# A change to a kernel

A Trainium2 kernel in Tile for eight cores. Each change is traced through the code before it is run; then its result is given, and at the end why.

## The inputs

From the reference program:

~~~python
D_MODEL = 1024
BATCH = 1
SEQ = 1024
DEPTH = 1
N_MIXERS = 4
HEAD_DIM = 64
N_Q_HEADS = D_MODEL // HEAD_DIM
N_KV_HEADS = 4
GQA_GROUP = N_Q_HEADS // N_KV_HEADS
ATTN_Q_DIM = N_Q_HEADS * HEAD_DIM
ATTN_KV_DIM = N_KV_HEADS * HEAD_DIM
ATTN_IN_DIM = ATTN_Q_DIM + 2 * ATTN_KV_DIM
SWA_WINDOW = 128
SWA_BLOCK = 128
MOBA_BLOCK = 256
MOBA_TOP_K = 3
MOBA_Q_CHUNK = 64
GLA_HEADS = 4
GLA_KEY_DIM = D_MODEL // (2 * GLA_HEADS)
GLA_VAL_DIM = D_MODEL // GLA_HEADS
GLA_GATE_RANK = 16
GLA_GATE_TEMP = 16.0
GLA_IN_DIM = 2 * GLA_HEADS * GLA_KEY_DIM + 2 * GLA_HEADS * GLA_VAL_DIM + GLA_GATE_RANK
HGRN_EXPAND = 128
HGRN_HEADS = D_MODEL // HGRN_EXPAND
HGRN_KEY_DIM = HGRN_EXPAND
HGRN_VAL_DIM = D_MODEL // HGRN_HEADS
HGRN_IN_DIM = 4 * D_MODEL
LIN_CHUNK = 64
D_FF = ((8 * D_MODEL + 3 * 256 - 1) // (3 * 256)) * 256
RMS_EPS = 1e-6
kernel_name = 'hybrid_swa_moba_gla_hgrn2_trunk'
_drawn_inputs = setup_float32
def setup_float32(seed: int = 0) -> dict:
    key = jax.random.key(0)
    ks = jax.random.split(key, 20)
    n_a, n_b, n_c, n_d = [(DEPTH - kind + N_MIXERS - 1) // N_MIXERS for kind in range(N_MIXERS)]
    def normal(k, shape):
        return jax.random.normal(k, shape, jnp.float32)
    def dense(k, shape, fan_in):
        return normal(k, shape) * (fan_in ** -0.5)
    def gain(k, shape):
        return 1.0 + 0.02 * normal(k, shape)
    return {
        'x': normal(ks[0], (BATCH, SEQ, D_MODEL)),
        'norm_mix': gain(ks[1], (DEPTH, D_MODEL)),
        'norm_ffn': gain(ks[2], (DEPTH, D_MODEL)),
        'swa_w_in': dense(ks[3], (n_a, D_MODEL, ATTN_IN_DIM), D_MODEL),
        'swa_sinks': 0.5 * normal(ks[4], (n_a, N_Q_HEADS)),
        'swa_w_out': dense(ks[5], (n_a, ATTN_Q_DIM, D_MODEL), ATTN_Q_DIM),
        'moba_w_in': dense(ks[6], (n_b, D_MODEL, ATTN_IN_DIM), D_MODEL),
        'moba_w_out': dense(ks[7], (n_b, ATTN_Q_DIM, D_MODEL), ATTN_Q_DIM),
        'gla_w_in': dense(ks[8], (n_c, D_MODEL, GLA_IN_DIM), D_MODEL),
        'gla_w_decay_up': dense(ks[9], (n_c, GLA_GATE_RANK, GLA_HEADS * GLA_KEY_DIM), GLA_GATE_RANK),
        'gla_b_decay': 0.1 * normal(ks[10], (n_c, GLA_HEADS * GLA_KEY_DIM)),
        'gla_out_norm': gain(ks[11], (n_c, GLA_VAL_DIM)),
        'gla_w_out': dense(ks[12], (n_c, GLA_HEADS * GLA_VAL_DIM, D_MODEL), GLA_HEADS * GLA_VAL_DIM),
        'hgrn_w_in': dense(ks[13], (n_d, D_MODEL, HGRN_IN_DIM), D_MODEL),
        'hgrn_lb_logits': 0.5 * normal(ks[14], (DEPTH, HGRN_HEADS * HGRN_KEY_DIM)),
        'hgrn_out_norm': gain(ks[15], (n_d, HGRN_VAL_DIM)),
        'hgrn_w_out': dense(ks[16], (n_d, HGRN_HEADS * HGRN_VAL_DIM, D_MODEL), HGRN_HEADS * HGRN_VAL_DIM),
        'ffn_w_gate_up': dense(ks[17], (DEPTH, D_MODEL, 2 * D_FF), D_MODEL),
        'ffn_w_down': dense(ks[18], (DEPTH, D_FF, D_MODEL), D_FF),
        'final_norm': gain(ks[19], (D_MODEL,)),
    }
def setup_float32(seed=0):
    import zlib
    import numpy as np
    out = dict(_drawn_inputs(seed))
    spreads = {}
    factors = {'norm_mix': 5.393, 'norm_ffn': 3.905, 'final_norm': 22.731, 'swa_sinks': 33.859}
    for name, (base, spread) in spreads.items():
        noise = np.random.default_rng([zlib.crc32(name.encode()), seed]).standard_normal(out[name].shape)
        drawn = base * np.exp(spread * noise) if base else spread * noise
        out[name] = __import__('jax').numpy.asarray(drawn.astype(out[name].dtype))
    for name, factor in factors.items():
        out[name] = (out[name] * factor).astype(out[name].dtype)
    return out
def setup_inputs():
    return {k: jnp.asarray(v).astype(jnp.bfloat16) for k, v in setup_float32(0).items()}
~~~

## The kernel

This version passes the check below.

~~~python
import functools
import concourse.bass as bass
from concourse import mybir
from concourse.kernels.custom_comms.operand import DstId, remote_transfer
from concourse.libnrt import (
    TRN2_NUM_CORES_PER_NODE,
    PhysicalAddress,
    get_dma_mask_from_physical,
    logical_to_physical_core_id,
)
from concourse.masks import make_identity
NODE = TRN2_NUM_CORES_PER_NODE
BF = mybir.dt.bfloat16
F16 = mybir.dt.float16
F32 = mybir.dt.float32
ALU = mybir.AluOpType
ACTF = mybir.ActivationFunctionType
ENG = mybir.EngineType
N_CORES = 8
TOK = 128
D = 1024
KD = D // 128
N_HEADS = 16
FH = 1408
NF = FH // 128
EPS = 1e-6
BIG = 1.0e30
SLOPES = [2.0 ** (-8.0 * (h + 1) / N_HEADS) for h in range(N_HEADS)]
GROUPS = [(0, 4), (4, 8), (8, 11)]
def input_shard_spec():
    return {
        "x": (None, ("core_a", "core_b", "hbm"), None),
        "ffn_w_down": (None, "hbm", None),
    }
@functools.cache
def _phys(node_id_4):
    return [
        logical_to_physical_core_id(lg, node_id_4, trn_type="TRN2")
        for lg in range(NODE)
    ]
def _mask(src, dst):
    return get_dma_mask_from_physical(src, dst)
def _n(mask):
    return bin(mask).count("1")
class _Arm:
    def __init__(self, arm):
        self.rank = arm.logical % N_CORES
        ph = _phys(arm.node_id_4 & 1)
        base = arm.logical - self.rank
        self.ph = [ph[base + r] for r in range(N_CORES)]
    def mask(self, src, dst):
        return _mask(self.ph[src], self.ph[dst])
    def send(self, cc, sem, dst_rank, dst, src):
        pa = PhysicalAddress.from_phys(self.ph[dst_rank])
        cc.remote_dma_fused(
            [
                remote_transfer(
                    dst_ids=[DstId(rid=pa.rid, pnc=pa.pnc)],
                    dma_engine_mask=self.mask(self.rank, dst_rank),
                    remote_sem=sem.sem,
                    src=src,
                    dst=dst,
                )
            ]
        )
def kernel(tc, ins, outs):
    nc = tc.nc
    with (
        tc.sbuf_pool(name="const", bufs=1) as cp,
        tc.sbuf_pool(name="work", bufs=3) as wp,
        tc.psum_pool(name="ps", bufs=1) as ps,
    ):
        with tc.manual_schedule():
            _kernel(tc, nc, ins, outs, cp, wp, ps)
SCHEDULE = """
K0o:PE xt0:PE q0:PE ev0a:DVE ev0b:ACT K1o:PE tab:ACT qe0:DVE K0p:PE q1:PE ke0:DVE
ke1:DVE s0:PE qe1:ACT K1p:PE r0a:DVE s1:PE r0b:DVE ke2:ACT q2:PE r1a:DVE x0a:ACT
r1b:DVE x0b:ACT ke3:DVE s2:PE s3:PE qe2:ACT Voa:PE n0:DVE x1a:ACT d0:DVE r2a:DVE
Vob:PE x1b:ACT r2b:DVE Vpa:PE x2a:ACT r3a:DVE Vpb:PE x2b:ACT r3b:DVE T0:PE x3a:ACT
n1:DVE d1:DVE s4:PE n2:DVE e0:ACT ve:DVE s5:PE d2:POOL T1:PE x3b:ACT q3:PE r4a:DVE
e1:ACT r4b:DVE r5a:DVE x4a:ACT p0:PE qe3:DVE T2:PE x4b:ACT o0:DVE s6:PE r5b:DVE
x5a:ACT p1:PE n4:DVE n3:DVE w0:PE d3:DVE e2:ACT o1:DVE x5b:ACT T3:PE d4:DVE p2:PE
r6a:DVE e3:ACT w1:PE o2:DVE r6b:DVE x6a:ACT p3:PE n5:DVE T4:PE d5:DVE x6b:ACT s7:PE
o3:DVE T5:PE e4:ACT r7a:DVE w2:PE e5:ACT r7b:DVE p4:PE n6:DVE x7a:ACT d6:DVE w3:PE
o4:DVE x7b:ACT T6:PE p5:PE e6:ACT n7:DVE w4:PE d7:DVE o5:DVE T7:PE p6:PE e7:ACT
tab2:ACT w5:PE o6:DVE p7:PE w6:PE o7:DVE w7:PE
"""
def _kernel(tc, nc, ins, outs, cp, wp, ps):
    sync_dep = mybir.DependencyInfo(
        mybir.DependencyClass.Sync, mybir.DependencyReason.DATA
    )
    def bank(tag, shape, dt=F32):
        bufs = 2 if tag in ("s", "pT") else 1
        return ps.tile(shape, dt, tag=tag, name=tag, bufs=bufs)
    xp_sb = cp.tile([128, D], BF, name="xp_sb")
    h2p = cp.tile([128, KD, TOK], BF, name="h2p")
    prt = [cp.tile([128, 512], BF, name=f"prt{j}") for j in range(2)]
    fin = [cp.tile([128, D], BF, name=f"fin{r}") for r in range(1, N_CORES)]
    x_sb = cp.tile([128, D], BF, name="x_sb")
    nw = cp.tile([16, 128], BF, name="nw")
    sink_b = cp.tile([128, N_HEADS], BF, name="sink_b")
    wf = cp.tile([128, D], BF, name="wf")
    win = ins["swa_w_in"][0].rearrange("(k p) c -> p k c", p=128)
    wk = [cp.tile([128, 4, 256], BF, name=f"wk{j}") for j in range(2)]
    wv = cp.tile([128, KD, 256], BF, name="wv")
    wq = [cp.tile([128, KD, 256], BF, name=f"wq{i}") for i in range(4)]
    issued = []
    def load(out, in_, window=4, eng=None):
        d = (eng or nc.sync).dma_start(out=out, in_=in_)
        if len(issued) >= window and eng is None:
            tc.add_manual_dep(
                d.ins, issued[-window].ins.name, sync_dep, reason="window"
            )
        issued.append(d)
        return d
    load(x_sb[:], ins["x"][0])
    load(wk[0][:], win[:, 0:4, 1024:1280])
    load(wk[1][:], win[:, 4:8, 1024:1280])
    nc.sync.dma_start(
        out=nw[0:8, :], in_=ins["norm_mix"][0].rearrange("(k p) -> k p", p=128)
    )
    nc.sync.dma_start(
        out=nw[8:16, :], in_=ins["norm_ffn"][0].rearrange("(k p) -> k p", p=128)
    )
    load(wq[0][:, 0:4], win[:, 0:4, 0:256])
    nc.sync.dma_start(
        out=sink_b[:], in_=ins["swa_sinks"][0].partition_broadcast(128)
    )
    load(wq[0][:, 4:8], win[:, 4:8, 0:256])
    for i in range(1, 4):
        for j in range(2):
            k4 = slice(4 * j, 4 * j + 4)
            load(wq[i][:, k4], win[:, k4, 256 * i : 256 * i + 256])
        if i == 1:
            for j in range(2):
                k4 = slice(4 * j, 4 * j + 4)
                load(wv[:, k4], win[:, k4, 1280:1536])
    pid = nc.sync.partition_id()
    half = nc.sync.snap((pid % 2) * FH)
    wov = ins["swa_w_out"][0].rearrange("(k p) c -> p k c", p=128)
    wo = [cp.tile([128, 2, D], BF, name=f"wo{j}") for j in range(4)]
    for j in range(4):
        load(wo[j][:], wov[:, 2 * j : 2 * j + 2, :])
    gu = ins["ffn_w_gate_up"][0].rearrange("(k p) c -> p k c", p=128)
    wg, wu = [], []
    for gi, (a, b) in enumerate(GROUPS):
        n = (b - a) * 128
        tg = [cp.tile([128, 4, n], BF, name=f"wg{gi}_{j}") for j in range(2)]
        tu = [cp.tile([128, 4, n], BF, name=f"wu{gi}_{j}") for j in range(2)]
        for tl, base in ((tg, 0), (tu, 2 * FH)):
            for j in range(2):
                load(
                    tl[j][:],
                    gu[:, 4 * j : 4 * j + 4, bass.ds(half + base + a * 128, n)],
                    window=3,
                )
        wg.append(tg)
        wu.append(tu)
    wdv = ins["ffn_w_down"][0].rearrange("(k p) c -> p k c", p=128)
    wd = []
    for f in range(0, NF, 2):
        n = min(2, NF - f)
        t = cp.tile([128, n, D], BF, name=f"wd{f}")
        load(t[:], wdv[:, f : f + n, :], window=3)
        wd.append(t)
    load(wf[:], ins["final_norm"][:].partition_broadcast(128), window=3)
    dist = cp.tile([128, 256], F32, name="dist")
    nc.gpsimd.iota(
        dist[:],
        pattern=[[-1, 256]],
        base=128,
        channel_multiplier=1,
        allow_small_or_imprecise_dtypes=True,
    )
    junk = cp.tile([128, D], BF, name="junk")
    wrm = cp.tile([128, 512], BF, name="wrm")
    eps_c = cp.tile([128, 1], F32, name="eps_c")
    nc.vector.memset(eps_c[:], EPS)
    warm = cp.tile([128, 1], F32, name="warm")
    ones = cp.tile([128, 128], BF, name="ones")
    nc.vector.memset(ones[:], 1.0)
    def table(func):
        nc.scalar.activation(warm[:], eps_c[:], func)
    def rsqrt(out, sumsq, bias=None):
        nc.scalar.activation(
            out, sumsq, ACTF.Sqrt, scale=1.0 / D, bias=eps_c[:] if bias is None else bias
        )
        nc.vector.reciprocal(out, out)
    kT = cp.tile([128, 4, 2, 256], F16, name="kT", tag="t4k")
    table(ACTF.Sqrt)
    warm_ps = bank("o", [128, 512])
    def warm_pe(n):
        for _ in range(n):
            nc.tensor.matmul(
                warm_ps[:], wrm[:, 0:128], wrm[:], start=True, stop=True
            )
    ident = cp.tile([128, 128], BF, name="ident")
    ident_h = cp.tile([128, 128], F16, name="ident_h")
    own = dist[:, 128:256]
    nc.vector.tensor_scalar(ident[:], own, 0.0, None, ALU.is_equal)
    nc.vector.tensor_scalar(ident_h[:], own, 0.0, None, ALU.is_equal)
    for lo, pattern, mult, op in (
        (128, [[-1, 128]], 1, ALU.is_ge),
        (0, [[1, 128]], -1, ALU.is_gt),
    ):
        nc.gpsimd.affine_select(
            out=dist[:, lo : lo + 128],
            in_=dist[:, lo : lo + 128],
            pattern=pattern,
            compare_op=op,
            fill=BIG,
            base=0,
            channel_multiplier=mult,
        )
    for c in range(2):
        nc.gpsimd.memset(kT[64 * c : 64 * c + 64, :, 1 - c], 0.0)
    bias = cp.tile([128, N_HEADS, 257], F32, name="bias")
    for h in range(N_HEADS):
        if h == 8:
            nc.vector.memset(wrm[:], 0.0)
            warm_pe(2)
        if h % 3 == 2:
            nc.scalar.mul(bias[:, h, 0:256], dist[:], SLOPES[h])
        else:
            nc.vector.tensor_scalar(
                bias[:, h, 0:256], dist[:], SLOPES[h], None, ALU.mult
            )
    nc.vector.tensor_scalar(bias[:, :, 256], sink_b[:], -1.0, None, ALU.mult)
    nsink = cp.tile([128, N_HEADS], F32, name="nsink")
    nc.vector.tensor_scalar(nsink[:], sink_b[:], -1.0, None, ALU.mult)
    with tc.collective(
        replica_groups=[list(range(N_CORES))],
        shared_outs=[xp_sb[:], h2p[:], prt[0][:], prt[1][:]] + [f[:] for f in fin],
        sems=4 + N_CORES - 1,
    ) as cc:
        s_h2 = cc.sems[0]
        s_pr = cc.sems[1:3]
        s_x = cc.sems[3]
        s_fin = cc.sems[4:]
        def switch(engine):
            for arm in tc.SwitchCoreId([engine], n=4 * NODE):
                yield _Arm(arm)
        for a in switch(ENG.Pool):
            prv, nxt = (a.rank - 1) % N_CORES, (a.rank + 1) % N_CORES
            a.send(cc, s_x, nxt, xp_sb[:], x_sb[:])
            cc.wait_inc(s_x, _n(a.mask(prv, a.rank)), acquire=[xp_sb[:]])
        for a in switch(ENG.Pool):
            if a.rank == 0:
                nc.gpsimd.memset(bias[:, :, 0:128], BIG)
        x1_ps = [None, None]
        def residual():
            for j in range(2):
                x1_ps[j] = bank("xb" if j else "xa", [128, 4, TOK])
                for m in range(4):
                    c = (4 * j + m) * 128
                    nc.tensor.matmul(
                        x1_ps[j][:, m],
                        x_sb[:, c : c + 128],
                        ident[:],
                        start=(m == 0),
                        stop=False,
                        skip_group_check=True,
                    )
        nwT_ps = bank("q", [128, 16], BF)
        nc.tensor.transpose(nwT_ps[:], nw[:], ident[0:16, 0:16])
        nwT = cp.tile([128, 16], F32, name="nwT")
        ss = cp.tile([128, 3], F32, name="ss")
        rstd = cp.tile([128, 2], F32, name="rstd")
        xn = [cp.tile([128, D], F16, name=f"xn{b}", tag=f"t2k{b}") for b in range(2)]
        junk2 = cp.tile([128, 512], BF, name="junk2")
        def sumsq(src, c):
            nc.scalar.activation(
                junk[:, 0:512], src[:, 0:512], ACTF.Square, accum_out=ss[:, c : c + 1]
            )
            nc.vector.tensor_tensor_reduce(
                out=junk2[:],
                in0=src[:, 512:1024],
                in1=src[:, 512:1024],
                scale=1.0,
                scalar=0.0,
                op0=ALU.mult,
                op1=ALU.add,
                accum_out=ss[:, 2:3],
            )
            nc.vector.tensor_tensor(
                ss[:, c : c + 1], ss[:, c : c + 1], ss[:, 2:3], ALU.add
            )
        sumsq(x_sb, 1)
        rsqrt(rstd[:, 1:2], ss[:, 1:2])
        nc.vector.tensor_scalar(xn[1][:], x_sb[:], rstd[:, 1:2], None, ALU.mult)
        nc.vector.tensor_copy(nwT[:], nwT_ps[:])
        hT = cp.tile([128, KD, 256], F16, name="hT")
        def xtrans(b):
            t_ps = [
                bank(tag, [128, 4, TOK], F16) for tag in (("s", "s") if b else ("pT", "o"))
            ]
            for k in range(KD):
                nc.tensor.transpose(
                    t_ps[k // 4][:, k % 4],
                    xn[b][:, k * 128 : k * 128 + 128],
                    ident_h[:],
                )
            return t_ps
        def evac(b, t_ps, j):
            bs = slice(128 * b, 128 * b + 128)
            if j == 0:
                nc.vector.tensor_tensor(
                    hT[:, 0:4, bs],
                    t_ps[0][:],
                    nwT[:, 0:4].unsqueeze(2).to_broadcast([128, 4, TOK]),
                    ALU.mult,
                )
            else:
                for k in range(4, 8):
                    nc.scalar.mul(hT[:, k, bs], t_ps[1][:, k - 4], nwT[:, k : k + 1])
        residual()
        warm_pe(3)
        to = xtrans(1)
        warm_pe(2)
        evac(1, to, 0)
        evac(1, to, 1)
        sumsq(xp_sb, 0)
        rsqrt(rstd[:, 0:1], ss[:, 0:1])
        nc.vector.tensor_scalar(xn[0][:], xp_sb[:], rstd[:, 0:1], None, ALU.mult)
        v = cp.tile([128, 2, 256], F16, name="v")
        qT = cp.tile([128, 8, TOK], F16, name="qT")
        k_ps = [None, None]
        v_ps = []
        def kproj(P, b):
            if k_ps[P] is None:
                k_ps[P] = bank("pT", [128, 256])
            bs = slice(128 * b, 128 * b + 128)
            for k in range(KD):
                nc.tensor.matmul(
                    k_ps[P][:, bs],
                    wk[k // 4][:, k % 4, P * 128 : P * 128 + 128],
                    hT[:, k, bs],
                    start=(k == 0),
                    stop=(k == KD - 1),
                )
        def kevac(g, copy):
            P, e = divmod(g, 2)
            for c in range(2):
                copy(
                    kT[64 * c : 64 * c + 64, g, c], k_ps[P][64 * e : 64 * e + 64, :]
                )
        def vproj(b, ks):
            if not v_ps:
                v_ps.append(bank("o", [128, 2, 256]))
            for k in ks:
                nc.tensor.matmul(
                    v_ps[0][:, b],
                    hT[:, k, 128 * b : 128 * b + 128],
                    wv[:, k],
                    start=(k == 0),
                    stop=(k == KD - 1),
                )
        def vevac(copy):
            copy(v[:], v_ps[0][:])
        st_q = {}
        def qproj(i):
            q_ps = bank("q", [128, 2, TOK])
            for c in range(2):
                for k in range(KD):
                    nc.tensor.matmul(
                        q_ps[:, c],
                        wq[i][:, k, 128 * c : 128 * c + 128],
                        hT[:, k, 128:256],
                        start=(k == 0),
                        stop=(k == KD - 1),
                    )
            st_q[i] = q_ps
        def qevac(i, eng):
            o, q_ps = qT[:, 2 * i : 2 * i + 2], st_q.pop(i)
            if eng == "ACT":
                nc.scalar.mul(o, q_ps[:], -0.125)
            else:
                nc.vector.tensor_scalar(o, q_ps[:], -0.125, None, ALU.mult)
        ngm = cp.tile([128, N_HEADS], F32, name="ngm")
        den = cp.tile([128, N_HEADS], F32, name="den")
        oT = cp.tile([128, KD, TOK], F16, name="oT")
        st_s, st_p, st_r, st_d, st_tp, st_t, st_o = {}, {}, {}, {}, {}, {}, {}
        def scores(t):
            g = t // 2
            s_ps = bank("s", [128, 2, 256])
            for e in range(2):
                nc.tensor.matmul(
                    s_ps[:, e], qT[:, t], kT[:, g, e], start=True, stop=True
                )
            st_s[t] = s_ps
        def rowmax(t, e):
            h = 2 * t + e
            nc.vector.tensor_tensor_reduce(
                out=bias[:, h, 0:256],
                in0=st_s[t][:, e],
                in1=bias[:, h, 0:256],
                scale=1.0,
                scalar=nsink[:, h : h + 1],
                op0=ALU.add,
                op1=ALU.min,
                accum_out=ngm[:, h : h + 1],
            )
        def exps(t, e):
            h = 2 * t + e
            if e == 0:
                st_p[t] = wp.tile([128, 2, 257], F16, name="p_sb", bufs=4)
            nc.scalar.activation(
                st_p[t][:, e],
                bias[:, h],
                ACTF.Exp,
                bias=ngm[:, h : h + 1],
                scale=-1.0,
                accum_out=den[:, h : h + 1],
            )
        def recip(t):
            st_r[t] = wp.tile([128, 2], F32, name="rd")
            nc.vector.reciprocal(st_r[t][:], den[:, 2 * t : 2 * t + 2])
        def diag(t, eng):
            dg = wp.tile([128, 2, 128], F16, name="dg")
            for e in range(2):
                (nc.gpsimd if eng == "POOL" else nc.vector).tensor_scalar(
                    dg[:, e], ident_h[:], st_r[t][:, e : e + 1], None, ALU.mult
                )
            st_d[t] = dg
        def transp(t):
            pT_ps = bank("pT", [128, 2, 2, TOK])
            for e in range(2):
                for b in range(2):
                    nc.tensor.matmul(
                        pT_ps[:, e, b],
                        st_p[t][:, e, 128 * b : 128 * b + 128],
                        st_d[t][:, e],
                        start=True,
                        stop=True,
                    )
            st_tp[t] = pT_ps
        def tevac(t, copy):
            pT_ps = st_tp.pop(t)
            pT = wp.tile([128, 2, 2, TOK], F16, name="pT")
            copy(pT[:], pT_ps[:])
            st_t[t] = pT
        def pv(t):
            g = t // 2
            if t % 4 == 0:
                st_o[0] = bank("o", [128, 4, TOK])
            o_ps = st_o[0][:, t % 4]
            for b in range(2):
                for e in range(2):
                    nc.tensor.matmul(
                        o_ps[64 * e : 64 * e + 64, :],
                        v[:, b, g * 64 : g * 64 + 64],
                        st_t[t][:, e, b],
                        start=(b == 0),
                        stop=(b == 1),
                    )
        def oevac(t, copy):
            copy(oT[:, t], st_o[0][:, t % 4])
        def outp(t):
            for m in range(KD):
                nc.tensor.matmul(
                    x1_ps[m // 4][:, m % 4],
                    wo[t // 2][:, t % 2, m * 128 : m * 128 + 128],
                    oT[:, t],
                    start=False,
                    stop=(t == 7),
                    skip_group_check=True,
                )
        copies = {"ACT": nc.scalar.copy, "DVE": nc.vector.tensor_copy}
        xt = {}
        def run(task, eng):
            op, arg = task[0], task[1:]
            if task == "xt0":
                xt[0] = xtrans(0)
            elif task in ("ev0a", "ev0b"):
                evac(0, xt[0], int(task == "ev0b"))
            elif task == "tab":
                table(ACTF.Exp)
            elif task == "tab2":
                table(ACTF.Sqrt)
            elif op == "K":
                kproj(int(arg[0]), int(arg[1] == "o"))
            elif op == "V":
                ks = range(4) if arg[1] == "a" else range(4, 8)
                vproj(int(arg[0] == "o"), ks)
            elif task == "ve":
                vevac(copies[eng])
            elif task[:2] == "qe":
                qevac(int(task[2]), eng)
            elif task[:2] == "ke":
                kevac(int(task[2]), copies[eng])
            elif op == "r":
                rowmax(int(arg[0]), int(arg[1] == "b"))
            elif op == "x":
                exps(int(arg[0]), int(arg[1] == "b"))
            elif op == "d":
                diag(int(arg), eng)
            elif op == "e":
                tevac(int(arg), copies[eng])
            elif op == "o":
                oevac(int(arg), copies[eng])
            else:
                {"q": qproj, "s": scores, "n": recip, "T": transp, "p": pv, "w": outp}[
                    op
                ](int(arg))
        for item in SCHEDULE.split():
            run(*item.split(":"))
        h2o = cp.tile([128, KD, TOK], BF, name="h2o", tag="t2k0")
        h2 = cp.tile([128, KD, TOK], BF, name="h2", tag="t2k1")
        x1b = cp.tile([128, KD, TOK], BF, name="x1b")
        sq = cp.tile([128, KD, TOK], BF, name="sq")
        for m in (4, 6):
            nc.vector.tensor_tensor(
                h2o[:, m : m + 2],
                x1_ps[1][:, m - 4 : m - 2],
                nwT[:, 8 + m : 10 + m].unsqueeze(2).to_broadcast([128, 2, TOK]),
                ALU.mult,
            )
        for m in range(4):
            nc.scalar.mul(h2o[:, m], x1_ps[0][:, m], nwT[:, 8 + m : 9 + m])
        for j in range(2):
            nc.scalar.activation(sq[:, 4 * j : 4 * j + 4], x1_ps[j][:], ACTF.Square)
        def proj(hT, w, tag, n, k_outer=False):
            acc = bank(tag, [128, n, TOK])
            order = (
                [(f, k) for k in (0, 4, 5, 1, 6, 7, 2, 3) for f in range(n)]
                if k_outer
                else [(f, k) for f in range(n) for k in range(KD)]
            )
            for f, k in order:
                nc.tensor.matmul(
                    acc[:, f],
                    w[k // 4][:, k % 4, f * 128 : f * 128 + 128],
                    hT[:, k],
                    start=(k == 0 and (f == 0 or not k_outer)),
                    stop=(k == KD - 1),
                    skip_group_check=True,
                )
            return acc
        def act_tile(name, gi):
            n = GROUPS[gi][1] - GROUPS[gi][0]
            sg = wp.tile([128, n, TOK], BF, name="sg")
            return n, sg, cp.tile([128, n, TOK], BF, name=f"act_{name}{gi}")
        rstd2 = cp.tile([128, TOK], F32, name="rstd2")
        act_own = []
        for gi in range(3):
            n = GROUPS[gi][1] - GROUPS[gi][0]
            g_ps = proj(h2o, wg[gi], "s", n, k_outer=(gi == 0))
            if gi == 0:
                ss_ps = bank("q", [128, TOK])
                for m in range(KD):
                    nc.tensor.matmul(
                        ss_ps[:], ones[:], sq[:, m], start=(m == 0), stop=(m == KD - 1)
                    )
                rsqrt(rstd2[:], ss_ps[:])
                table(ACTF.Silu)
                for m in range(KD):
                    nc.vector.scalar_tensor_tensor(
                        h2[:, m],
                        x1_ps[m // 4][:, m % 4],
                        nwT[:, 8 + m : 9 + m],
                        rstd2[:],
                        ALU.mult,
                        ALU.mult,
                    )
                for a in switch(ENG.Pool):
                    a.send(cc, s_h2, a.rank ^ 1, h2p[:], h2[:])
                    cc.wait_inc(s_h2, _n(a.mask(a.rank ^ 1, a.rank)), acquire=[h2p[:]])
                for j in range(2):
                    nc.scalar.copy(x1b[:, 4 * j : 4 * j + 4], x1_ps[j][:])
            u_ps = proj(h2o, wu[gi], "pT", n)
            n, sg, act = act_tile("o", gi)
            gs = wp.tile([128, n, TOK], F32, name="gs", bufs=2)
            ur = wp.tile([128, n, TOK], BF, name="ur")
            rb = rstd2[:].unsqueeze(1).to_broadcast([128, n, TOK])
            nc.vector.tensor_tensor(gs[:], g_ps[:], rb, ALU.mult)
            nc.scalar.activation(sg[:], gs[:], ACTF.Silu)
            nc.vector.tensor_tensor(ur[:], u_ps[:], rb, ALU.mult)
            nc.vector.tensor_tensor(act[:], sg[:], ur[:], ALU.mult)
            act_own.append(act)
        act_prt = []
        for gi in range(3):
            n = GROUPS[gi][1] - GROUPS[gi][0]
            g_ps = proj(h2p, wg[gi], "s", n)
            u_ps = proj(h2p, wu[gi], "pT", n)
            n, sg, act = act_tile("p", gi)
            nc.scalar.activation(sg[:], g_ps[:], ACTF.Silu)
            nc.vector.tensor_tensor(act[:], sg[:], u_ps[:], ALU.mult)
            act_prt.append(act)
        table(ACTF.Sqrt)
        def down(acc, acts, j, first):
            for f in range(NF):
                gi = f // 4
                nc.tensor.matmul(
                    acc[:],
                    acts[gi][:, f - GROUPS[gi][0]],
                    wd[f // 2][:, f % 2, 512 * j : 512 * j + 512],
                    start=(first and f == 0),
                    stop=(first and f == NF - 1),
                    skip_group_check=True,
                )
        for j in range(2):
            d_ps = bank("o" if j else "q", [128, 512])
            down(d_ps, act_prt, j, True)
            pout = cp.tile([128, 512], BF, name=f"pout{j}")
            nc.scalar.copy(pout[:], d_ps[:])
            for a in switch(ENG.Pool):
                a.send(cc, s_pr[j], a.rank ^ 1, prt[j][:], pout[:])
        for a in switch(ENG.Pool):
            for j in range(2):
                cc.wait_inc(
                    s_pr[j], _n(a.mask(a.rank ^ 1, a.rank)), acquire=[prt[j][:]]
                )
        x2w = cp.tile([128, 512], F32, name="x2w", tag="t4k")
        y = cp.tile([128, D], BF, name="y")
        ssf = cp.tile([128, 2], F32, name="ssf")
        d2 = [bank("xb" if j else "xa", [128, 512]) for j in range(2)]
        for j in range(2):
            for m in range(4):
                nc.tensor.matmul(
                    d2[j][:, m * 128 : m * 128 + 128],
                    x1b[:, 4 * j + m],
                    ident[:],
                    start=(m == 0),
                    stop=False,
                    skip_group_check=True,
                )
        rs = cp.tile([128, 1], F32, name="rs")
        for j in range(2):
            cs = slice(512 * j, 512 * j + 512)
            down(d2[j], act_own, j, False)
            nc.tensor.matmul(
                d2[j][:],
                ident[:],
                prt[j][:],
                start=False,
                stop=True,
                skip_group_check=True,
            )
            nc.scalar.activation(
                junk[:, cs], d2[j][:], ACTF.Square, accum_out=ssf[:, j : j + 1]
            )
            if j == 0:
                nc.vector.tensor_tensor(x2w[:], d2[j][:], wf[:, cs], ALU.mult)
                nc.vector.tensor_scalar(
                    ssf[:, 0:1], ssf[:, 0:1], 1.0 / D, EPS, ALU.mult, ALU.add
                )
        rsqrt(rs[:], ssf[:, 1:2], bias=ssf[:, 0:1])
        nc.scalar.mul(y[:, 0:512], x2w[:], rs[:])
        nc.vector.scalar_tensor_tensor(
            y[:, 512:1024], d2[1][:], rs[:], wf[:, 512:1024], ALU.mult, ALU.mult
        )
        for a in switch(ENG.Pool):
            if a.rank:
                a.send(cc, s_fin[a.rank - 1], 0, fin[a.rank - 1][:], y[:])
            else:
                for r in range(1, N_CORES):
                    cc.wait_inc(
                        s_fin[r - 1], _n(a.mask(r, 0)), acquire=[fin[r - 1][:]]
                    )
        ov = outs[0][0].rearrange("(r p) f -> r p f", p=TOK)
        for a in switch(ENG.SP):
            if a.rank == 0:
                nc.sync.dma_start(out=ov[0], in_=y[:])
                for r in range(1, N_CORES):
                    nc.sync.dma_start(out=ov[r], in_=fin[r - 1][:])
~~~

## The check

Each version is built for the chip and then run in the instruction-level simulator with its race detector on. The run must end, and the outputs must be finite and agree with the reference within bounds. A version can fail by a data race, a semaphore race, a deadlock, NaN or inf, wrong values, a read of memory that it has not written, or a refusal by the build. The simulator fills memory that was never written with NaN and refuses most reads of bytes that still belong to an earlier tile. Tile gives a tile its slot at its first write; tiles of one tag take their slots in the order in which the code first writes them, while other ready work may be reordered; a deadlock over slots is found when the kernel is built.

## Change 1, to the kernel above

~~~diff
--- before.py
+++ after.py
@@ -73,17 +73,17 @@
         with tc.manual_schedule():
             _kernel(tc, nc, ins, outs, cp, wp, ps)
 SCHEDULE = """
-K0o:PE xt0:PE q0:PE ev0a:DVE ev0b:ACT K1o:PE tab:ACT qe0:DVE K0p:PE q1:PE ke0:DVE
-ke1:DVE s0:PE qe1:ACT K1p:PE r0a:DVE s1:PE r0b:DVE ke2:ACT q2:PE r1a:DVE x0a:ACT
-r1b:DVE x0b:ACT ke3:DVE s2:PE s3:PE qe2:ACT Voa:PE n0:DVE x1a:ACT d0:DVE r2a:DVE
-Vob:PE x1b:ACT r2b:DVE Vpa:PE x2a:ACT r3a:DVE Vpb:PE x2b:ACT r3b:DVE T0:PE x3a:ACT
-n1:DVE d1:DVE s4:PE n2:DVE e0:ACT ve:DVE s5:PE d2:POOL T1:PE x3b:ACT q3:PE r4a:DVE
-e1:ACT r4b:DVE r5a:DVE x4a:ACT p0:PE qe3:DVE T2:PE x4b:ACT o0:DVE s6:PE r5b:DVE
-x5a:ACT p1:PE n4:DVE n3:DVE w0:PE d3:DVE e2:ACT o1:DVE x5b:ACT T3:PE d4:DVE p2:PE
-r6a:DVE e3:ACT w1:PE o2:DVE r6b:DVE x6a:ACT p3:PE n5:DVE T4:PE d5:DVE x6b:ACT s7:PE
-o3:DVE T5:PE e4:ACT r7a:DVE w2:PE e5:ACT r7b:DVE p4:PE n6:DVE x7a:ACT d6:DVE w3:PE
-o4:DVE x7b:ACT T6:PE p5:PE e6:ACT n7:DVE w4:PE d7:DVE o5:DVE T7:PE p6:PE e7:ACT
-tab2:ACT w5:PE o6:DVE p7:PE w6:PE o7:DVE w7:PE
+K0o:PE K1o:PE A1:ACT P1:DVE q0:PE P2:DVE A2:ACT tab:ACT P3:DVE P4:DVE qe0:DVE xt0:PE
+q1:PE ev0b:ACT ev0a:DVE qe1:ACT K0p:PE Voa:PE ke0:ACT K1p:PE ke1:ACT s0:PE ke2:ACT
+s1:PE r0a:DVE q2:PE ke3:ACT r0b:DVE x0a:ACT r1a:DVE s2:PE r1b:DVE x0b:ACT Vob:PE
+r2a:DVE x1a:ACT Vpa:PE r2b:DVE x2a:ACT n0:DVE s3:PE d0:DVE Vpb:PE x1b:ACT qe2:DVE
+r3a:DVE T0:PE x2b:ACT s4:PE n1:DVE d1:DVE q3:PE ve:ACT r3b:DVE e0:ACT r4a:DVE x3a:ACT
+n2:DVE T1:PE r4b:DVE d2:POOL p0:PE x3b:ACT qe3:DVE s5:PE o0:DVE e1:ACT s6:PE r5a:DVE
+w0:PE x4a:ACT n3:DVE r5b:DVE T2:PE x4b:ACT d3:DVE p1:PE r6a:DVE e2:ACT T3:PE o1:DVE
+s7:PE r6b:DVE e3:ACT p2:PE r7a:DVE w1:PE x5a:ACT o2:DVE r7b:DVE x5b:ACT p3:PE n4:DVE
+w2:PE d4:DVE x6a:ACT n5:DVE d5:DVE x6b:ACT T4:PE o3:DVE T5:PE e4:ACT n6:DVE w3:PE
+d6:DVE x7a:ACT e5:DVE p4:PE x7b:ACT T6:PE o4:DVE e6:ACT p5:PE n7:DVE d7:DVE w4:PE
+o5:DVE T7:PE p6:PE e7:ACT tab2:ACT w5:PE o6:DVE p7:PE w6:PE o7:DVE w7:PE
 """
 def _kernel(tc, nc, ins, outs, cp, wp, ps):
     sync_dep = mybir.DependencyInfo(
@@ -181,10 +181,12 @@
     nc.vector.memset(ones[:], 1.0)
     def table(func):
         nc.scalar.activation(warm[:], eps_c[:], func)
-    def rsqrt(out, sumsq, bias=None):
+    def sqrt(out, sumsq, bias=None):
         nc.scalar.activation(
             out, sumsq, ACTF.Sqrt, scale=1.0 / D, bias=eps_c[:] if bias is None else bias
         )
+    def rsqrt(out, sumsq, bias=None):
+        sqrt(out, sumsq, bias)
         nc.vector.reciprocal(out, out)
     kT = cp.tile([128, 4, 2, 256], F16, name="kT", tag="t4k")
     table(ACTF.Sqrt)
@@ -215,19 +217,19 @@
     for c in range(2):
         nc.gpsimd.memset(kT[64 * c : 64 * c + 64, :, 1 - c], 0.0)
     bias = cp.tile([128, N_HEADS, 257], F32, name="bias")
-    for h in range(N_HEADS):
-        if h == 8:
+    def build_bias(h):
+        if h == 5:
             nc.vector.memset(wrm[:], 0.0)
             warm_pe(2)
-        if h % 3 == 2:
+        if h % 2:
             nc.scalar.mul(bias[:, h, 0:256], dist[:], SLOPES[h])
         else:
             nc.vector.tensor_scalar(
                 bias[:, h, 0:256], dist[:], SLOPES[h], None, ALU.mult
             )
-    nc.vector.tensor_scalar(bias[:, :, 256], sink_b[:], -1.0, None, ALU.mult)
+    for h in range(11):
+        build_bias(h)
     nsink = cp.tile([128, N_HEADS], F32, name="nsink")
-    nc.vector.tensor_scalar(nsink[:], sink_b[:], -1.0, None, ALU.mult)
     with tc.collective(
         replica_groups=[list(range(N_CORES))],
         shared_outs=[xp_sb[:], h2p[:], prt[0][:], prt[1][:]] + [f[:] for f in fin],
@@ -244,9 +246,6 @@
             prv, nxt = (a.rank - 1) % N_CORES, (a.rank + 1) % N_CORES
             a.send(cc, s_x, nxt, xp_sb[:], x_sb[:])
             cc.wait_inc(s_x, _n(a.mask(prv, a.rank)), acquire=[xp_sb[:]])
-        for a in switch(ENG.Pool):
-            if a.rank == 0:
-                nc.gpsimd.memset(bias[:, :, 0:128], BIG)
         x1_ps = [None, None]
         def residual():
             for j in range(2):
@@ -262,16 +261,16 @@
                         skip_group_check=True,
                     )
         nwT_ps = bank("q", [128, 16], BF)
-        nc.tensor.transpose(nwT_ps[:], nw[:], ident[0:16, 0:16])
         nwT = cp.tile([128, 16], F32, name="nwT")
         ss = cp.tile([128, 3], F32, name="ss")
         rstd = cp.tile([128, 2], F32, name="rstd")
         xn = [cp.tile([128, D], F16, name=f"xn{b}", tag=f"t2k{b}") for b in range(2)]
         junk2 = cp.tile([128, 512], BF, name="junk2")
-        def sumsq(src, c):
+        def sumsq_act(src, c):
             nc.scalar.activation(
                 junk[:, 0:512], src[:, 0:512], ACTF.Square, accum_out=ss[:, c : c + 1]
             )
+        def sumsq_dve(src):
             nc.vector.tensor_tensor_reduce(
                 out=junk2[:],
                 in0=src[:, 512:1024],
@@ -282,17 +281,24 @@
                 op1=ALU.add,
                 accum_out=ss[:, 2:3],
             )
+        def sumsq_add(c):
             nc.vector.tensor_tensor(
                 ss[:, c : c + 1], ss[:, c : c + 1], ss[:, 2:3], ALU.add
             )
-        sumsq(x_sb, 1)
+        sumsq_act(x_sb, 1)
+        sumsq_dve(x_sb)
+        sumsq_add(1)
         rsqrt(rstd[:, 1:2], ss[:, 1:2])
         nc.vector.tensor_scalar(xn[1][:], x_sb[:], rstd[:, 1:2], None, ALU.mult)
-        nc.vector.tensor_copy(nwT[:], nwT_ps[:])
+        for h in range(11, N_HEADS):
+            build_bias(h)
+        for a in switch(ENG.Pool):
+            if a.rank == 0:
+                nc.gpsimd.memset(bias[:, :, 0:128], BIG)
         hT = cp.tile([128, KD, 256], F16, name="hT")
         def xtrans(b):
             t_ps = [
-                bank(tag, [128, 4, TOK], F16) for tag in (("s", "s") if b else ("pT", "o"))
+                bank(tag, [128, 4, TOK], F16) for tag in (("s", "s") if b else ("s", "o"))
             ]
             for k in range(KD):
                 nc.tensor.transpose(
@@ -314,14 +320,16 @@
                 for k in range(4, 8):
                     nc.scalar.mul(hT[:, k, bs], t_ps[1][:, k - 4], nwT[:, k : k + 1])
         residual()
-        warm_pe(3)
+        warm_pe(1)
+        nc.tensor.transpose(nwT_ps[:], nw[:], ident[0:16, 0:16])
+        nc.vector.tensor_copy(nwT[:], nwT_ps[:])
+        nc.vector.tensor_scalar(bias[:, :, 256], sink_b[:], -1.0, None, ALU.mult)
+        nc.vector.tensor_scalar(nsink[:], sink_b[:], -1.0, None, ALU.mult)
+        warm_pe(1)
         to = xtrans(1)
-        warm_pe(2)
+        warm_pe(1)
         evac(1, to, 0)
         evac(1, to, 1)
-        sumsq(xp_sb, 0)
-        rsqrt(rstd[:, 0:1], ss[:, 0:1])
-        nc.vector.tensor_scalar(xn[0][:], xp_sb[:], rstd[:, 0:1], None, ALU.mult)
         v = cp.tile([128, 2, 256], F16, name="v")
         qT = cp.tile([128, 8, TOK], F16, name="qT")
         k_ps = [None, None]
@@ -473,6 +481,20 @@
                 xt[0] = xtrans(0)
             elif task in ("ev0a", "ev0b"):
                 evac(0, xt[0], int(task == "ev0b"))
+            elif task == "P1":
+                sumsq_dve(xp_sb)
+            elif task == "A1":
+                sumsq_act(xp_sb, 0)
+            elif task == "P2":
+                sumsq_add(0)
+            elif task == "A2":
+                sqrt(rstd[:, 0:1], ss[:, 0:1])
+            elif task == "P3":
+                nc.vector.reciprocal(rstd[:, 0:1], rstd[:, 0:1])
+            elif task == "P4":
+                nc.vector.tensor_scalar(
+                    xn[0][:], xp_sb[:], rstd[:, 0:1], None, ALU.mult
+                )
             elif task == "tab":
                 table(ACTF.Exp)
             elif task == "tab2":
~~~

### Trace

1. Hunks in order.
- `SCHEDULE`: tasks reordered, some engines changed (ke0, ke1, ke3, ve to ACT; qe2, e5 to DVE); adds A1, A2, P1–P4. Touches PSUM tags s, pT, o, q and SBUF tags p_sb, rd, dg, pT.
- `rsqrt` split into `sqrt` plus reciprocal.
- `build_bias(h)`: the engine choice changes; wrm memset and `warm_pe(2)` at h == 5; only h 0..10 built first. The column 256 and `nsink` writes move later.
- The rank 0 Pool memset of bias moves below the builds of 11..15.
- The `nwT` transpose and copy move after `residual()`.
- `sumsq` splits in three; the prev-block norm moves into tasks.
- `xtrans(0)` takes tags s, o instead of pT, o; warm counts change.

2. Does every task name reach its branch? `task == "P1"` through `"P4"`, `"A1"`, `"A2"` stand above the `op` tests, and "p1" is lower case, so pv is not confused with P1. The new list holds s, r, x, n, d, T, e, p, o, w for 0..7, K and V in four each, q, qe and ke in four each, xt0, ev0a, ev0b, tab, tab2. None is missing.

3. Are moved values written before their first read? `nwT` is first read by `evac(1, to, 0)`; above it now stand `nc.tensor.transpose(nwT_ps[:], ...)` and `nc.vector.tensor_copy(nwT[:], nwT_ps[:])`. `nsink` is first read by r0a, and `bias[:, h]` with column 256 by x0a; both are written before `xtrans(1)`. Every h in 0..15 is built, by `range(11)` and `range(11, N_HEADS)`. wrm is memset at h == 5 before the first `warm_pe(2)`, and no warm_pe stands earlier. All are written first.

4. Could the rank 0 mask be overwritten by a late build? `nc.gpsimd.memset(bias[:, :, 0:128], BIG)` comes after the 11..15 loop in the code. Later writes of bias are column 256, which is disjoint, and the rowmax output in place. The memset depends on DVE and ACT builds that need nothing from Pool after the send, so Pool cannot block itself; `dist` was finished on Pool before the collective. The mask survives.

5. Prev norm: A1 writes `ss[:, 0:1]`, P1 writes `ss[:, 2:3]`, P2 adds, A2 puts the root in `rstd[:, 0:1]`, P3 inverts, P4 writes xn[0]. xt0 comes after P4. `ss[:, 2:3]` was last read by `sumsq_add(1)`, earlier on DVE. The DVE drain alone does not make such a chain safe, as the Trainium skill's page "VectorE: DVE Perf Modes" says, but these are tile accesses, whose waits Tile generates. xp_sb is read only after `cc.wait_inc(s_x, ..., acquire=[xp_sb[:]])`.

6. Tag s, two slots. xtrans(1) takes A and B; evac(1,0) reads A, evac(1,1) reads B. xt0 takes A, freed by evac(1,0). s0 takes B, s1 takes A after ev0a, which precedes it. s2 needs r0a and r0b: "r0b x0a r1a s2". s3 needs r1b: "s2 r1b ... s3". s4 needs r2b, which precedes s3. s5 needs r3b, listed before e0. s6 needs r4b, listed before d2. s7 needs r5b, listed before T2. The FFN tile needs r6b. No tile waits on a reader listed after it.

7. Tag pT, two slots. K0o and K1o take both; nothing held pT earlier, and xtrans no longer uses it. T0 needs ke0 and ke1, T1 needs ke2 and ke3; all four stand before s2. T2 needs e0, T3 e1, T4 e2, T5 e3, T6 e4, T7 e5; the tail reads "T5 e4 ... e5 p4 x7b T6 ... T7", so each is earlier.

8. Tag o, one slot: warm_ps, xt0's second tile, v_ps, then st_o twice. The last warm_pe is before the schedule. Voa needs ev0b, listed before qe1. p0 needs ve, listed before e0. p4 replaces st_o after o3: "T4 o3 T5 ... p4". o0..o3 all run before p4, so `st_o[0]` names the right tile. Tag q: nwT_ps is copied before q0; q1 follows qe0, q2 qe1, q3 qe2. Does the later first write of nwT_ps upset the order? It is still ahead of q0.

9. Do accumulation groups break? On the page "PSUM — Partial Sum Buffer" of the Trainium skill, a first matmul clears the bits of the whole bank on the quadrants it writes, but not the data. K0p starts in k_ps[0] after K0o has finished, K1p likewise. Voa opens columns 256..511 of v_ps and Vob closes them before Vpa starts the other half; no matmul between Voa and Vob writes bank o. The second warm_pe and xtrans write neither xa nor xb, so the residual's open sums stay intact. w0..w7 follow residual with `start=False`.

10. Data order. s0: qe0, ke0 precede. s2: qe1, ke1. s4: qe2 and ke2 precede ("qe2 r3a T0 x2b s4"). s6: qe3 and ke3 precede. ke0 follows K0p, ke2 and ke3 follow K1p, so both halves are complete. K0p reads `hT[:, :, 0:128]`, written by ev0b and ev0a just before. x1b comes after x2a, but `st_p` is keyed by t, so p_sb tiles do not mix. n1 follows x1b, n7 follows x7b. d2 on POOL precedes T2 and reads rd and ident_h in SBUF only.

11. SBUF rings. p_sb has 4: x4a needs T0, x5a T1, x6a T2, x7a T3; all earlier. rd has 3: n3 needs d0, n5 needs d2, n7 needs d4. dg has 3: d3 needs T0, d5 T2, d7 T4, listed far earlier. The pT copies have 3: e3 needs p0, e5 p2, e7 p4; "p2 ... e5" and "p4 ... e7" hold. o then w: w0 after o0, w5 after o5, w7 after o7.

12. New operands. ke1 and ke3 on ACT read partitions 64–127 of PSUM and write SBUF at 0 and 64; dim 0 steps one row, and fp16 is written to SBUF, not PSUM. ke2 already moved between halves on ACT. qe2 and e5 on DVE have one PSUM input. A2 runs before `tab`, and later Sqrt calls follow tab2. The function tables affect speed only, since a load is placed where needed.

13. Weighing. No access lacks a writer, no slot waits for a later reader, and the collective's sends and waits are unchanged in number and order. The riskiest new access is xt0 writing a slot of tag s that xtrans(1) held; `evac(1, to, 0)`, placed before the schedule, closes it. The forecast is that the version passes.

Verdict before the run: it passes the check (chance of passing: 94 in 100).

### Result

The version passed the check.

## Why change 1 passed

A near version deadlocked:

~~~text
concourse.bass_interp.DeadlockException: Deadlock detected!
Tile pT_1422 (needed by I-1424, InstMatmult from kernel.py::304) is waiting for a slot of tag 'pT' (without tag= or offset=, a tile's tag is its name) of pool 'ps' (bufs=2); all of that tag's slots are held by pT_1379, pT_1388.
If the tiles on a line above must be live at the same time, raise bufs= for their tag or give some of them another tag.
Core 0, ins I-1425, InstMatmult from kernel.py::304 deadlocked waiting for instruction I-1424, InstMatmult from kernel.py::304 to start in instruction I-1425
[cut]
~~~

From that version to this one:

~~~diff
--- before.py
+++ after.py
@@ -299,5 +299,5 @@
         def xtrans(b):
             t_ps = [
-                bank(tag, [128, 4, TOK], F16) for tag in (("s", "s") if b else ("pT", "o"))
+                bank(tag, [128, 4, TOK], F16) for tag in (("s", "s") if b else ("s", "o"))
             ]
             for k in range(KD):
~~~

The place most easily broken is the second transpose. The new `SCHEDULE` puts `K0o:PE K1o:PE` before `xt0:PE`. Tag pT has two slots, because `bank` gives `bufs = 2 if tag in ("s", "pT")`, so `k_ps[0]` and `k_ps[1]` hold both. They are read by `ke0`–`ke3`. `ke0` and `ke1` also need `K0p`, and `ke2` and `ke3` need `K1p`. Both projections read the half of `hT` that `ev0a` and `ev0b` write from `xt0`'s tiles. A pT tile in `xt0` would therefore wait on itself.

`(("s", "s") if b else ("s", "o"))` keeps `xt0` off pT. Its s slot was read by `evac(1, to, 0)`, placed before the schedule, so it comes free.

The near version has `("pT", "o")` there and deadlocks. pT_1422 finds all slots held by pT_1379 and pT_1388, which by the code are `k_ps[0]` and `k_ps[1]`, the only tiles of that pool and tag written before `xt0`. By the hunk's line count, kernel.py::304 is `nc.tensor.transpose(`.

The kernel before the change used `("pT", "o")` safely because its order was `K0o:PE xt0:PE`, with `K1o` only after `ev0a`. The deciding rule, that a tile waits until a slot of its tag is free, comes from the message.

On a chip. No chip run of this version is shown, and a pass in the simulator leaves that open.

The trace in hindsight. The forecast was right. Steps 6 and 7 decided it: step 6 gives `xt0` the s slot that `evac(1, 0)` frees, and step 7 notes that "K0o and K1o take both" pT slots and that xtrans no longer uses the tag. Neither says that a pT tile in `xt0` would close a cycle through `K0p`, `K1p` and the `ke` tasks, though the facts for it are there. Recounts of the s, pT, o, q, p_sb, rd, dg and pT-copy orders agree with the new `SCHEDULE`. The build settles the doubt on slot order; the run settles the doubts on the rank 0 mask and the moved `nwT`, in the simulator only. No step rested on left-out lines.

To carry over. When a schedule moves a task ahead of the readers of a two-slot tag, list which tiles hold the slots at that point. Then check whether releasing them needs the output of the very task that asks for another.
